# A change to a kernel

A Trainium2 kernel in raw Bass. Each change is traced through the code before it is run; then its result is given, and at the end why.

## The inputs

From the reference program:

~~~python
D_MODEL = 1024
BATCH = 1
SEQ = 512
DEPTH = 2
HEAD_DIM = 64
ROPE_DIMS = HEAD_DIM // 4
ROPE_THETA = 500000.0
Q_BLOCK = 128
CONV_W = 3
CONV_WIDTH = 512
DIFF_HEADS = 4
DIFF_V_DIM = 2 * HEAD_DIM
NSA_HEADS = 8
NSA_GROUPS = 2
NSA_HPG = NSA_HEADS // NSA_GROUPS
CMP_BLOCK = 32
CMP_STRIDE = 16
SEL_BLOCK = 64
SEL_TOPK = 16
N_LOCAL_SEL = 2
WINDOW = 512
PHI_HIDDEN = 128
BRANCH_WIDTH = 512
N_BRANCHES = 3
D_FF = 2816
ALPHA = (2 * DEPTH) ** 0.25
BETA = (8 * DEPTH) ** -0.25
LN_EPS = 1e-5
NEG = -1e30
BIG = 1e30
COL_SIZES = (CONV_WIDTH, CONV_WIDTH, CONV_WIDTH,
             DIFF_HEADS * 2 * HEAD_DIM, DIFF_HEADS * 2 * HEAD_DIM, DIFF_HEADS * DIFF_V_DIM,
             NSA_HEADS * HEAD_DIM, 6 * NSA_GROUPS * HEAD_DIM, N_BRANCHES * NSA_HEADS,
             N_BRANCHES * D_MODEL)
D_IN = sum(COL_SIZES)
SPLIT_POINTS = tuple(int(c) for c in np.cumsum(COL_SIZES)[:-1])
N_MIXERS = 2
N_A_LAYERS = (DEPTH + 1) // 2
N_B_LAYERS = DEPTH // 2
RMS_EPS = 1e-6
def setup_inputs(seed=0):
    out = dict(first_inputs(seed))
    for name, value in second_inputs(seed + 1).items():
        if name != "x":
            out[name + "_2"] = value
    return out
def setup_inputs(seed=0):
    import zlib
    import numpy as np
    out = dict(_drawn_inputs(seed))
    spreads = {}
    factors = {'diff_lambda': 2.957,
     'diff_subln': 6.569,
     'ffn_conv_b': 3.234,
     'a_gate_b_2': 8.0,
     'b_w1_2': 8.0,
     'b_w2_2': 8.0,
     'b_a0_2': 3.055,
     'b_a1_2': 3.023,
     'b_a2_2': 3.154,
     'b_gn_b_2': 8.0,
     'nsa_cmp_pos': 4.416,
     'a_conv_b_2': 3.256,
     'a_b_out_2': 3.48}
    for name, (base, spread) in spreads.items():
        noise = np.random.default_rng([zlib.crc32(name.encode()), seed]).standard_normal(out[name].shape)
        drawn = base * np.exp(spread * noise) if base else spread * noise
        out[name] = __import__('jax').numpy.asarray(drawn.astype(out[name].dtype))
    for name, factor in factors.items():
        out[name] = (out[name] * factor).astype(out[name].dtype)
    return out
~~~

## The kernel

This version passes the check below. Parts that the changes do not touch are left out, as marked.

~~~python
import concourse.bass as bass
from concourse import mybir
from concourse.alu_op_type import AluOpType as ALU
from contextlib import ExitStack
import math
import numpy as np
F32 = mybir.dt.float32
F32R = mybir.dt.float32r
ACT = mybir.ActivationFunctionType
AXX = mybir.AxisListType.X
P = 128
S = 512
D = 1024
KT = D // P
ST = S // P
DEPTH = 2
# ... lines 17 to 22 left out
NCMP = (S - CMP_BLOCK) // CMP_STRIDE + 1
DFF = 2816
FT = DFF // P
ALPHA = (2 * DEPTH) ** 0.25
LN_EPS = 1e-5
NEG = -1e30
SCALE = HD ** -0.5
RING = 4
CHUNK = 8 * P
C_Z, C_DV, C_VSG, C_PHI, C_MERGE, C_WO, C_UP, C_DOWN = 28, 4, 4, 4, 36, 8, 2 * FT, 24
# ... lines 33 to 37 left out
B_WO = B_MERGE + C_MERGE
B_UP = B_WO + C_WO
B_DOWN = B_UP + C_UP
CPL = B_DOWN + C_DOWN
Z_AB, Z_AC, Z_AV, Z_DQ, Z_DK, Z_NQ, Z_KC, Z_VC, Z_KS, Z_KW = 0, 4, 8, 12, 16, 20, 24, 25, 26, 27
# ... lines 43 to 49 left out
PCOL = {}
# ... lines 51 to 65 left out
MH, MT = 4, 2
# ... lines 67 to 75 left out
SUB = 32
C_LRU_IN, C_LRU_GATE, C_LRU_OUT = 16, 4, 8
# ... lines 78 to 85 left out
B_LRU = DEPTH * CPL
# ... lines 87 to 97 left out
SPLIT_RUNS = ((B_LRU, C_LRU_IN), (B_LRU_OUT, C_LRU_OUT + C_TAIL), (B_RWO, C_RWO + C_TAIL))
SPL = CPL - C_PHI
def n_split(c):
    if c < CPL:
        return c if c <= B_PHI else c - C_PHI
    return DEPTH * SPL + sum(min(max(c - b, 0), n) for b, n in SPLIT_RUNS)
HI0 = KT
SRC = {n: KT * i for i, n in enumerate(("lru_in", "lru_out", "q0", "o0", "up0", "rwo", "q1", "o1", "up1"))}
# ... lines 106 to 132 left out
def build(nc, a, out, stop=None):
    ctx = ExitStack()
    with ctx:
# ... lines 136 to 139 left out
        ps = ctx.enter_context(nc.psum_tensor("ps", [P, 8, 512], F32))
        def both(name, shape):
            base = -(-nc.sbuf_base // 32) * 32
# ... lines 143 to 147 left out
        def over(name, first, n, dt=F32):
# ... lines 149 to 151 left out
        X, XL = over("X", 0, KT), over("X_lo", 0, KT, F32R)
        AH = over("source_hi", 8, KT, F32R)
        XH, XHF = AH, AH.bitcast(F32)
        Z = over("Z", 16, 28)
# ... lines 156 to 161 left out
        def tiles(*parts):
            return [t[:, i, :] for t in parts for i in range(t.shape[1])]
        SWAP = over("SWAP", 68, 2)
# ... lines 165 to 167 left out
        YH = tiles(over("Y_hi_a", 28, 4, F32R), over("Y_hi", 16, 8, F32R))
        YLs = tiles(over("Y_lo_a", 44, 4, F32R), over("Y_lo_b", 24, 4, F32R), over("Y_lo_c", 36, 4, F32R))
        RS = sb("RS", [P, S])
# ... lines 171 to 174 left out
        T1 = over("T1", 60, KT)
# ... lines 176 to 178 left out
        N, NL = over("N", 56, KT), over("N_lo", 56, KT, F32R)
# ... lines 180 to 192 left out
        PAR = sb("PAR", [P, NPAR])
# ... lines 194 to 198 left out
        AM = sb("AM", [P, 2, 4, 4])
        LAM = sb("LAM", [P, 2 * HD + 8])
        MS = sb("MS", [P, 2, ST * DH])
        LE = sb("LE", [P, 2, 2, 2, P + 2])
        def cst(name):
            c, n = CCOL[name]
            return CST[:, c:c + n]
        def par(name, i=0, n=None):
            c, m = PCOL[name]
            return PAR[:, c + i:c + (m if n is None else i + n)]
# ... lines 209 to 213 left out
        x_ready = sem("x_ready")
        out_done = sem("out_done")
        zc = sem("zc")
# ... lines 217 to 243 left out
        mg = sem("mg")
        x1pre = sem("x1pre")
        x2pre = sem("x2pre")
        x1 = sem("x1")
        up_a = sem("up_a")
        up_c = sem("up_c")
# ... lines 250 to 260 stand in the diff
        MID = sb("MID", [P, 3, KT, RC])
        YC_ADD = LE[:].rearrange("p a b c t -> p (a b c t)")[:, 0:HPG * HD]
        MN = MEMT.rearrange("p t n -> p (t n)").rearrange("p (k s) -> p k s", k=KT)
        CST2 = CST2T.rearrange("p t n -> p (t n)")
        MK = Z[:, 8:12, :].rearrange("p k s -> p (k s)").rearrange("p (k s) -> p k s", k=KT)
        MV = Z[:, 12:16, :].rearrange("p k s -> p (k s)").rearrange("p (k n) -> p k n", k=2)
        MNH, MNL = [t.rearrange("p t n -> p (t n)").rearrange("p (k s) -> p k s", k=KT) for t in (MEM_HI, MEM_LO)]
# ... lines 268 to 284 left out
        PU = RS[:].rearrange("p (a q i) -> p a q i", a=2, q=QU)
# ... lines 286 to 303 left out
        def par2(name, i=0, n=None):
            c, m = P2COL[name]
            return PAR2[:, c + i:c + (m if n is None else i + n)]
# ... lines 307 to 325 left out
        MEM_FACTOR, MEM_FACTOR_T = SOLVE_TMP[:, 0:S2], MS[:, 0, 0:2]
        KEYS1 = Z[:, 24:28, :].rearrange("p k s -> p (k s)").rearrange("p (k s) -> p k s", k=KT)
        keys_moved = sem("keys_moved")
        lru_in = sem("lru_in")
# ... lines 330 to 335 left out
        scaled = sem("scaled")
# ... lines 337 to 339 left out
        src_hi, src_lo = sem("src_hi"), sem("src_lo")
# ... lines 341 to 348 left out
        kk = {k: sem(f"kk_{k}") for k in ("sum", "root", "cast", "done")}
# ... lines 350 to 359 left out
        def _(sp):
            for j in range(RING):
                sp.dma_start(ring[:, j, :], a["weights"][j]).then_inc(landed[j], 16)
                if j < 2:
                    half = slice(j * KT // 2, (j + 1) * KT // 2)
                    sp.dma_start(X[:, half, :], a["x"][:, half, :]).then_inc(x_in[j], 16)
            sp.dma_start(CST[:], a["cst"]).then_inc(cst_in, 16)
            sp.dma_start(PAR2[:], a["par2"]).then_inc(par2_in, 16)
# ... lines 368 to 372 left out
            for n in range(0, KT, 2):
                sp.wait_ge(xr2, 6 * KT + n + 2)
                sp.dma_start(out[:, n:n + 2, :], X[:, n:n + 2, :]).then_inc(out_done, 16)
            sp.wait_ge(out_done, KT // 2 * 16)
        @block.tensor
        def _(pe):
# ... lines 379 to 393 left out
            def first_quad(split, bank, hi, lo, ready, base, step=1, banks_free=None, lanes=RING - 1, before=None, skewed=False):
                def step_of(k, j):
                    pe.wait_ge(ready, base + step * (k + 1))
                    if k == 0:
                        pe.wait_ge(w_lo, split + (j + 1))
                        if banks_free is not None:
                            pe.wait_ge(banks_free[0], banks_free[1] + (j + 1))
                    ins = three(ps[:, bank + j, :], wh(j, k), wl(j, k), tile(hi, k), tile(lo, k), k == 0, k == KT - 1)
                    if k == KT - 1:
                        ins.then_inc(used, 1)
                if skewed:
                    for j in range(2):
                        for k in range(2):
                            step_of(k, j)
                    for j in range(2):
                        step_of(2, j)
                    for k in range(3):
                        step_of(k, 2)
                for k in range(3 if skewed else 0, KT):
                    if before is not None and k == before[0]:
                        before[1]()
                    for j in range(lanes):
                        step_of(k, j)
                for j in range(lanes, RING):
                    if banks_free is not None:
                        pe.wait_ge(banks_free[0], banks_free[1] + (j + 1))
                    product(split + j, j, bank + j, hi, lo)
            def product(split, j, bank, hi, lo, mid=None):
                pe.wait_ge(w_lo, split + 1)
                for k in range(KT):
                    if mid is not None and k == KT - 2:
                        mid()
                    ins = three(ps[:, bank, :], wh(j, k), wl(j, k), tile(hi, k), tile(lo, k), k == 0, k == KT - 1)
                ins.then_inc(used, 1)
            def tokens(split, j, part, n):
                pe.wait_ge(w_lo, split + 1)
                for t in range(ST):
                    for e in range(2):
                        k, c = 2 * part + e, slice(t * P, t * P + P)
                        ins = three(ps[:, t, 0:n], XH[:, k, c], XL[:, k, c], RH[:, j, e * 512:e * 512 + n],
# ... lines 434 to 440 stand in the diff
                pe.wait_ge(ln["dve"], at * LN_DVE + LN_SUM)
                mm(ps[:, 4, :], cst("mean"), RS[:], start=True, stop=False)
                pe.wait_ge(ln["qadd"], at * (KT - 3) + KT - 3)
                mm(ps[:, 5, :], cst("mean"), QSUM, start=True, stop=False)
            def sums_of(l, i, n):
                at, last = l * 2 + i, n == KT - 1
                pe.wait_ge(ln["xc"], at * KT + n + 1)
                ins = mm(ps[:, 4, :], cst("mean"), X[:, n, :], start=False, stop=last)
                if last:
                    ins.then_inc(ln["sums"], 1)
                pe.wait_ge(ln["act"], at * LN_ACT + n + 1)
# ... lines 452 to 457 stand in the diff
                if u > 0:
                    pe.wait_ge(at_exp, l * NU + u)
                for m in ((0, 1, 2, 3) if kind == "diff" else (0, 2, 1, 3)):
                    if kind == "diff":
                        h, o = 2 * which + m // 2, (m % 2) * HD
                        q, k = Z[o:o + HD, Z_DQ + h, qi * P:W], Z[o:o + HD, Z_DK + h, 0:W]
# ... lines 464 to 470 left out
            def turn(l, u, i):
# ... lines 472 to 480 left out
                elif U_CS <= u < U_SEL:
# ... lines 482 to 491 left out
            def values(l, u, i):
                kind, qi, which = UNITS[u]
                t = HEADS_BEFORE[u] + i
                if i == 0:
                    if u == 0:
                        pe.wait_ge(cs_step, l * CS_STEPS + 2)
                    elif U_CS <= u < U_SEL:
# ... lines 499 to 507 left out
                        h = 2 * which + i
                        o, v = ps[:, 6, i * P:i * P + P], DV[:, kb, h * P:h * P + P]
                    else:
                        c = kind * P + (i // 2) * HD
                        o, v = ps[:, 6, i * HD:i * HD + HD], VSG[:, kb, c:c + HD]
                    ins = mm(o, PT[:, t % 4, kb * P:kb * P + P], v, start=(kb == 0), stop=(kb == qi))
                ins.then_inc(at_av, 1)
# ... lines 515 to 521 stand in the diff
                        product(W0 + i * RING + j, j, j, XH, XL)
                def rotate(r0, r1):
                    for r in range(r0, r1):
                        if r > R_NQ:
                            pe.wait_ge(rope, l * NR + r - 1)
                        elif r >= 4:
                            pe.wait_ge(rope, l * NR + r - 3)
                        mm(ps[:, rot_bank(r), :], cst("rot"), Z[:, ROPE_TILES[r], :], start=True, stop=True).then_inc(rot, 1)
                pe.wait_ge(cst_in, 16)
                pe.wait_ge(const_r, 1)
                for q in range(Z_DQ // RING, C_Z // RING):
                    for j in range(RING):
                        pe.wait_ge(zc, l * C_Z + q * RING + (j + 1))
                        product(W0 + q * RING + j, j, j, XH, XL)
                        if q == C_Z // RING - 1 and j == 0:
                            pe.wait_ge(zc, l * C_Z + q * RING + RING)
                            rotate(R_KC, R_NQ)
                    if Z_DQ // RING < q < C_Z // RING - 1:
                        rotate((q - 1) * RING - Z_DQ, q * RING - Z_DQ)
                pe.wait_ge(zc, l * C_Z + C_Z + 4)
                for j in range(RING):
                    tokens(W0 + (B_VSG + j), j, j, VSG_N)
# ... lines 544 to 560 left out
                    ins = nc.tensor.transpose(ps[:, 6, kv * NB:kv * NB + NB], HB[:, kv, :], cst("ident")[0:NB, 0:NB])
# ... lines 562 to 584 left out
                        ins = nc.tensor.transpose(ps[0:NCMP, 4 + h // 4, (h % 4) * P:(h % 4) * P + P], CS[:, qi, h, :], cst("ident"))
# ... lines 586 to 614 left out
                        ins = nc.tensor.transpose(ps[:, c, t * P:t * P + P], YB[:, t, c, :], cst("ident"))
# ... lines 616 to 618 left out
                for c in range(4):
                    for t in range(ST):
                        ins = nc.tensor.transpose(ps[:, 4 + c, t * P:t * P + P],
                                                  YC[:, t, 2 * c:2 * c + 2, :].rearrange("p h d -> p (h d)"), cst("ident"))
                    ins.then_inc(ytr, 1)
                def branch(b, p, c):
                    pe.wait_ge(w_lo, W0 + (n_split(B_BR) + c + 1))
# ... lines 626 to 637 left out
                        branch(b, p, 4 * b + p)
                first_quad(W0 + n_split(B_WO), 0, MR, ML, y_lo, l * Y_N + 12, 1, (mg, l * 24 + 24), skewed=True)
                shift(l, 0)
                for j in range(RING):
                    pe.wait_ge(x1pre, l * RING + RING + (j + 1))
                    product(W0 + (n_split(B_WO) + RING + j), j, j, MR, ML)
# ... lines 644 to 650 stand in the diff
                        product(W0 + i * RING + (n_split(B_UP) + j), j, j, XH, XL)
                for i in range(2):
                    if i == 1:
                        shift(l, 1)
                    for n in range(4):
                        pe.wait_ge(up_c, l * C_UP + C_UP + n + 1)
                        pe.wait_ge(x2pre, l * RING + (i * RING + n + 1))
                        last = i == 1 and n == RING - 1
                        if last:
                            sums(l, 1)
                        for c in range(3):
                            f = 3 * n + c
                            pe.wait_ge(up_h, l * FT + min(8 * c + 8, FT) + 2)
                            pe.wait_ge(w_lo, W0 + (i * 12 + n_split(B_DOWN) + f + 1))
                            for k in range(8 * c, min(8 * c + 8, FT)):
                                if last and k == FT - 2:
                                    sums_of(l, 1, KT - 2)
                                ins = three(ps[:, n, :], wh(f % RING, k - 8 * c), wl(f % RING, k - 8 * c), FHR[:, k, :], FL[:, k, :],
# ... lines 669 to 674 stand in the diff
                pe.wait_ge(rms_sq, i * KT + KT)
                mm(ps[:, 5, :], cst("mean"), SQ2[(KT - 1) % 2], start=False, stop=True).then_inc(rms_var, 1)
            def mem_squares():
                pe.wait_ge(scaled, 4 + KT)
                pe.wait_ge(mem_y, 1)
                mm(ps[:, 5, 0:S2], cst("mean"), MSUM, start=True, stop=True)
                for t in range(2):
                    ins = mm(ps[:, 5, S2 + t:S2 + t + 1], MSUM[:, t * P:t * P + P], cst("mean")[:, 0:1], start=True, stop=True)
                ins.then_inc(rms_var, 1)
            def mem_keys(first, c, bank):
                arrived((first + c) // RING, c % RING)
# ... lines 686 to 695 stand in the diff
                if event is not None:
                    other = (bank + RING) % 8
                    for j in range(RING):
                        if j == 1:
                            pe.wait_ge(in_add, IN_AT[event] + 1)
                            mm(ps[:, other + 3, :], cst("mean"), SQX[:, 0, :], start=True, stop=True).then_inc(rms_var, 1)
                        if j == 3:
                            pe.wait_ge(rms_std, event + 1)
                        product(n_split(first) + RING + j, j, other + j, hi, lo)
                    done = 2
                    if tiles > 2 * RING:
                        for j in range(RING):
                            pe.wait_ge(free, base + RING + j + 1)
                            product(n_split(first) + 2 * RING + j, j, bank + j, hi, lo)
                        done = 3
                if third is not None:
                    third()
                if tiles > done * RING:
                    with pe.Fori(done, tiles // RING) as i:
                        for j in range(RING):
                            pe.wait_ge(free, i * RING + (base + j + 1))
                            product(i * RING + (n_split(first) + j), j, bank + j, hi, lo)
            def tail(l):
# ... lines 719 to 722 left out
                def values(c):
                    half, j = c // RING, c % RING
                    pe.wait_ge(w_lo, n_split(B + c + half * C_MQ) + 1)
# ... lines 726 to 733 left out
                gemm(B + RING, C_MQ, AH, NL, scaled, C_LRU_IN + l * KT, SRC[f"q{l}"], 0, 3 + 6 * l, skewed=True,
                     second=lambda: pe.wait_ge(mv, l * 4 + 2))
                pe.wait_ge(scaled, 4 + C_LRU_IN + l * KT + KT)
# ... lines 737 to 769 left out
                for c in range(KT):
                    h = c // MT
                    if c >= 4:
                        pe.wait_ge(src_lo, SRC[f"o{l}"] + c - 3)
# ... lines 774 to 776 left out
                gemm(B + B_MO, C_MO, AH, YL, t_ready, l * 32 + 8, SRC[f"o{l}"], 4)
                rms_out(4 + 6 * l)
                for h in range(2):
                    U = B + B_MFF + h * (C_HUP + C_HDN)
                    gemm(U, C_HUP, AH, NL, mup_r, l * F2T + h * HALF, SRC[f"up{l}"] if h == 0 else None, 4, 5 + 6 * l if h == 0 else None)
                    with pe.Fori(0, 2) as i:
                        for n in range(4):
                            pe.wait_ge(t_ready, i * 4 + (l * 32 + 16 + h * KT + n + 1))
                            for c in range(2):
                                j = (2 * n + c) % RING
                                pe.wait_ge(mup, l * F2T + h * HALF + 8 * c + 8)
                                pe.wait_ge(w_lo, i * 8 + (n_split(U + C_HUP) + 2 * n + c + 1))
                                for k in range(8):
                                    ins = three(ps[:, n, :], wh(j, k), wl(j, k), HR[:, 8 * c + k, :], HL[:, 8 * c + k, :],
# ... lines 791 to 797 stand in the diff
                arrived((B_LRU + C_LRU_IN + c) // RING, c)
                if c == 0:
                    pe.wait_ge(rms_std, 2)
                if c == 1:
                    pe.wait_ge(scaled, 4 + C_LRU_IN)
                if c >= 2:
# ... lines 804 to 814 left out
            gemm(B_LRU_OUT, C_LRU_OUT, AH, ZL2[:, 16:24, :], t_ready, 0, SRC["lru_out"], skewed=True)
# ... lines 816 to 885 left out
            def kk_cast(n):
                if n >= 2:
                    pe.wait_ge(kk["done"], n - 1)
                head_cast(4 + n % 2, n).then_inc(kk["cast"], 1)
            def diagonal_grams(n):
# ... lines 891 to 893 left out
                for c in range(RC):
                    for h in range(2):
                        rows, t = slice(h * HD, h * HD + HD), slice(c * P, c * P + P)
# ... lines 897 to 941 left out
                        ins = nc.tensor.transpose(ps[:, o, (2 * e + n) * P:(2 * e + n) * P + P], src[:, n0 + n, t], cst("ident"))
                ins.then_inc(rw["tr"], 1)
                for n in range(2):
                    ins = nc.tensor.transpose(ps[:, o + 1, n * P:n * P + P], VH[:, n0 + n, t], cst("ident"))
# ... lines 946 to 964 left out
                    ins = nc.tensor.transpose(ps[:, o + 2, q * P:q * P + P], X0[:, q, :], cst("ident"))
# ... lines 966 to 972 left out
            def inverse(u):
                B, o, n0, t, c = unit(u)
                pe.wait_ge(rw["xt0c"], u + 1)
                pe.wait_ge(rw["zc"], u + 1)
# ... lines 977 to 988 left out
            def right_upper(u):
# ... lines 990 to 993 left out
                right_side(u, slice(0, HD), True).then_inc(rw["p"], 1)
# ... lines 995 to 1000 left out
            def to_lower_half(u):
                B, o, n0, t, c = unit(u)
                rows = slice(HD, P)
# ... lines 1004 to 1015 left out
            def turn_output(u):
                B, o, n0, t, c = unit(u)
                bank = 4 * ((u + 1) % 2) + 3
# ... lines 1019 to 1022 left out
                    nc.tensor.transpose(ps[:, bank, n * P:n * P + P], YTOK[:, 2 * n:2 * n + 2, :].rearrange("p q i -> p (q i)"), cst("ident"))
# ... lines 1024 to 1067 left out
        def _(act):
# ... lines 1069 to 1075 left out
            def last_slot(quad):
                round_chunk(quad, RING - 1)
            def round_run(quad, before):
                act.wait_ge(used, before)
                for j in range(RING - 1):
                    round_chunk(quad, j)
            def squared(l, i, n):
                at = l * 2 + i
                if n == KT - 1:
                    av(JUNK[:], cst("eps"), ACT.Sqrt)
                act.wait_ge(ln["xc"], at * KT + n + 1)
                if n >= 2:
                    act.wait_ge(ln["qadd"], at * (KT - 3) + max(1, n - 2))
# ... lines 1089 to 1099 stand in the diff
                        act.wait_ge(s["y"], at * KT + n + 1)
                        av(X[:, n, :], X[:, n, :], ACT.Identity, bias=par(bias, n, 1)).then_inc(xr2, 1)
                        if n >= 1:
                            av(SQX[:, n - 1, :], X[:, n - 1, :], ACT.Square).then_inc(rms_sq, 1)
                        act.wait_ge(xr2, n + 1)
                        av(AH[:, n, :], X[:, n, :], ACT.Copy, scale=par2("ln", n, 1)).then_inc(src_hi, 1)
                    av(SQX[:, KT - 1, :], X[:, KT - 1, :], ACT.Square).then_inc(rms_sq, 1)
                else:
# ... lines 1108 to 1114 stand in the diff
            act.sem_inc(x2pre, 4)
            act.sem_inc(up_c, 4)
            act.sem_inc(up_h, 2)
            for free in (scaled, t_ready, mup_r, rkv):
                act.sem_inc(free, 4)
            for j in range(RING - 1):
                round_chunk(0, j)
                if j < 2:
                    act.wait_ge(x_in[j], 16)
                    for n in range(j * KT // 2, (j + 1) * KT // 2):
                        av(XH[:, n, :], X[:, n, :], ACT.Copy).then_inc(src_hi, 1)
            last_slot(0)
            act.wait_ge(cst_in, 16)
            for l in range(DEPTH):
                C, Q = l * CPL, l * (CPL // RING)
                act.wait_ge(x_ready, l * 16 + 16)
                act.dma_start(PAR[:], a["par"][l]).then_inc(par_in, 16)
                for j in range(RING):
# ... lines 1133 to 1135 left out
                    av(Z[:, j, :], ps[:, j, :], ACT.Copy).then_inc(zc, 1)
                with act.Fori(1, Z_NQ // RING) as i:
                    for j in range(RING):
                        act.wait_ge(used, C + i * RING + (j + 1))
                        ahead(Q + i, j)
                        av(Z[:, bass.ds(i * RING + j, 1), :], ps[:, j:j + 1, :], ACT.Copy).then_inc(zc, 1)
                for q, first in ((Z_NQ // RING, Z_KC), (Z_NQ // RING + 1, Z_NQ)):
                    for j in range(RING):
                        act.wait_ge(used, C + q * RING + (j + 1))
                        ahead(Q + q, j)
                        av(Z[:, first + j, :], ps[:, j, :], ACT.Copy).then_inc(zc, 1)
# ... lines 1147 to 1177 left out
                def exps(u):
# ... lines 1179 to 1182 left out
                    for m in range(4):
                        ins = av(PROB[:, (u % 2) * 4 + m, 0:W], ps[:, m, 0:W], ACT.Exp, bias=AM[:, u % 2, 1, m:m + 1],
                                 scale=SCALE, accum_out=AM[:, u % 2, 2, m:m + 1])
# ... lines 1186 to 1191 left out
                for u in range(NU):
# ... lines 1193 to 1200 left out
                    if u == 1:
                        act.wait_ge(cs_step, l * CS_STEPS + 3)
                        av(CS[:], CS[:], ACT.Exp, scale=SCALE).then_inc(cs_step, 1)
# ... lines 1204 to 1211 left out
                    if u == U_SEL + 8:
                        act.wait_ge(yb_step, l * 4 + 2)
                        av(MS[:, 1, :], MS[:, 0, :], ACT.Sqrt, bias=cst("eps"), scale=1.0 / P).then_inc(yb_step, 1)
# ... lines 1215 to 1239 left out
                def up(i, first):
                    for e in range(2):
                        act.wait_ge(up_h, l * FT + i * 2 + (e + 1))
                        for v in range(2):
                            j = 2 * e + v
                            act.wait_ge(used, C + B_UP + i * RING + (j + 1))
# ... lines 1246 to 1248 left out
                            av(T1[:, j, :], ps[:, j, :], ACT.Identity, bias=PAR[:, bass.ds(f + PCOL["up_b"][0], 1)],
                               scale=PAR[:, bass.ds(f + (PCOL["up_w"][0] + 2 * 2 * FT), 1)]).then_inc(up_a, 1)
                        act.wait_ge(up_c, l * C_UP + i * RING + (2 * e + 5))
                        av(T1[:, 4 + e, :], T1[:, 2 * e, :], ACT.Gelu).then_inc(up_g, 1)
# ... lines 1253 to 1266 left out
            def root(i, bank=5, cols=S):
                act.wait_ge(rms_var, i + 1)
                av(RS[:, 0:cols], ps[:, bank, 0:cols], ACT.Sqrt, bias=par2("rms_eps")).then_inc(rms_std, 1)
            def late_tiles(c):
                return () if c <= RING else range(2 * (c - RING - 1), 2 * (c - RING) + (c == KT)) if c <= KT else (c,)
            def split_in(residual, gain, first=0, end=KT + 1):
                for n in range(first, end):
                    if n < KT:
                        act.wait_ge(xr2, residual * KT + n + 1)
                        av(AH[:, n, :], X[:, n, :], ACT.Copy, scale=gain[:, n:n + 1]).then_inc(src_hi, 1)
                    if n >= 1:
                        av(SQX[:, n - 1, :], X[:, n - 1, :], ACT.Square).then_inc(rms_sq, 1)
            def gain(l, i):
# ... lines 1280 to 1314 left out
            def tail(l):
# ... lines 1316 to 1319 left out
                def values_copied(half):
                    for t in range(2):
                        av(MV[:, t, half * 512:half * 512 + 512], ps[:, 6 - 2 * half + t, :], ACT.Copy,
                           scale=MEM_FACTOR_T[:, t:t + 1]).then_inc(mv, 1)
# ... lines 1324 to 1339 left out
                def exps(qi):
# ... lines 1341 to 1343 left out
                    for h in range(MH):
                        ins = av(MP[:, qi % 2, h, :], ps[:, 2 * (qi % 2) + h // 2, (h % 2) * S2:(h % 2) * S2 + S2], ACT.Exp,
                                 bias=AM[:, qi % 2, 1, h:h + 1], scale=(MT * P) ** -0.5, accum_out=AM[:, qi % 2, 2, h:h + 1])
# ... lines 1347 to 1444 left out
            def lru_gates(c):
                act.wait_ge(used, B_LRU + C_LRU_IN + c + 1)
                for b in range(4):
                    n = (c // 2) * 4 + b
                    av((T if c % 2 else Y)[:, n, :], ps[:, 4 * ((c + 1) % 2) + b, :], ACT.Sigmoid,
                       bias=par2("gate_b", (c % 2) * KT + n, 1)).then_inc(lru_gate, 1)
# ... lines 1451 to 1455 left out
            for half in range(2):
                tiles = range(4 * half, 4 * half + 4)
# ... lines 1458 to 1515 left out
            def exps(n):
# ... lines 1517 to 1525 left out
                av(Y[:, 8 + n % 2, :], Y[:, n, :], ACT.Identity, scale=par2("k_a", n, 1), bias=GB[:, n:n + 1]).then_inc(rw["exp"], 1)
# ... lines 1527 to 1529 left out
            def diagonal(n):
# ... lines 1531 to 1533 left out
                for h in range(2):
                    for b in range(P // SUB):
                        rows = slice(b * SUB, b * SUB + SUB)
# ... lines 1537 to 1570 left out
            def bias(n):
                act.wait_ge(rw["bv"], n + 1)
                av(N[:, n, :], N[:, n, :], ACT.Identity, bias=par2("gn_b", n, 1)).then_inc(rw["bias"], 1)
# ... lines 1574 to 1593 left out
            def below_copied(u):
# ... lines 1595 to 1597 left out
                for b in range(2):
                    rows = slice(b * HD + SUB, b * HD + 2 * SUB)
                    ins = av(ZI[rows, :, b * HD:b * HD + SUB], z[rows, :, b, :], ACT.Copy)
                ins.then_inc(rw["zc"], 1)
# ... lines 1602 to 1605 left out
            def right_copied(u, rows, ready, done):
                B, o, n0, t = unit(u)
                act.wait_ge(rw[ready], u + 1)
                av(PU[rows, 0].rearrange("p (n h) i -> p n (h i)", n=2), ps[rows, o:o + 2, 0:P], ACT.Copy).then_inc(rw[done], 1)
            def solution_copied(u, rows, ready, done):
                B, o, n0, t = unit(u)
                act.wait_ge(rw[ready], u + 1)
                av(PU[rows, 1].rearrange("p q i -> p (q i)"), ps[rows, o + 2, 2 * P:4 * P], ACT.Copy).then_inc(rw[done], 1)
# ... lines 1614 to 1620 left out
            def output_root(u):
                act.wait_ge(rw["var"], u + 1)
                av(GN3, GN2, ACT.Sqrt, bias=par2("gn_eps"), scale=1.0 / HD).then_inc(rw["root"], 1)
            def output_high(u):
# ... lines 1625 to 1627 left out
                if u < 4 * (RC - 1):
                    ins.then_inc(rw["hi"], 1)
                else:
                    ins.then_inc(src_hi, 2)
# ... lines 1632 to 1636 left out
            for u in range(RU):
# ... lines 1638 to 1660 left out
                if u in (1, 2):
                    bias(2 * u + 2)
                    bias(2 * u + 3)
# ... lines 1664 to 1669 left out
            last_slot(B_RWO // RING)
            act.dma_start(MK, D3).then_inc(keys_moved, 16)
            av(MNH, MN, ACT.Copy).then_inc(mem_hi, 1)
            out_tiles(B_RWO, 8, gain(1, 1))
# ... lines 1674 to 1676 left out
        def _(dve):
            v = nc.vector
            tt, ts, stt = v.tensor_tensor, v.tensor_scalar, v.scalar_tensor_tensor
            def remainder(lo, whole, hi, done, each=1):
                tt(lo, whole, hi, ALU.subtract).then_inc(done, each)
            def layer_norm(l, i, gain, bias, done, each):
# ... lines 1683 to 1713 stand in the diff
                for n in range(RING):
                    dve.wait_ge(used, ready + each * (n + 1))
                    stt(X[:, n, :], xl[:, n, :], ALPHA, ps[:, n, :], ALU.mult, ALU.add).then_inc(done, 1)
                    dve.drain()
# ... lines 1718 to 1724 stand in the diff
                    tt(X[:, n, :], X[:, n, :], SHIFT, ALU.subtract).then_inc(s["xc"], 1)
                def squares(n):
                    dve.wait_ge(s["act"], at * LN_ACT + n + 1)
                    tt(QSUM, SQ[0] if n == 1 else QSUM, SQ[n % 2], ALU.add).then_inc(s["qadd"], 1)
                def ahead_of(n):
                    stt(X[:, n, :], xl[:, n, :], ALPHA, SHIFT, ALU.mult, ALU.subtract)
                    dve.drain()
                    stt(X[:, n, :], XHF[:, n, :], ALPHA, X[:, n, :], ALU.mult, ALU.add)
                dve.drain()
                tt(RS[:], X[:, 0, :], X[:, 1, :], ALU.add)
                squares(1)
                ahead_of(RING)
                for n in (2, 3):
                    dve.drain()
                    tt(RS[:], RS[:], X[:, n, :], ALU.add)
                    squares(n)
                for n in range(RING, KT):
                    dve.drain()
                    dve.wait_ge(used, ready + each * (n + 1))
                    tt(X[:, n, :], X[:, n, :], ps[:, n - RING, :], ALU.add).then_inc(s["xc"], 1)
# ... lines 1745 to 1801 left out
            for n in range(KT):
                dve.wait_ge(src_hi, n + 1)
                remainder(XL[:, n, :], X[:, n, :], XHF[:, n, :], x_ready, 2)
            dve.wait_ge(cst_in, 16)
            v.tensor_copy(MASK[:, 0:P], cst("ident"))
            v.tensor_copy(MASK[:, P:2 * P], cst("maskneg")).then_inc(const_r, 1)
            for l in range(DEPTH):
# ... lines 1809 to 1815 left out
                dve.wait_ge(zc, l * C_Z + 4 + Z_DQ)
# ... lines 1817 to 1840 left out
                for kv in range(2):
                    for half in range(2):
                        p0 = PCOL["pos"][0] + kv * CMP_BLOCK + half * CMP_STRIDE
                        for g in range(NG):
                            for odd in range(2):
                                r = slice(odd * HD, odd * HD + HD)
                                src = Z[r, Z_KC + kv, :] if g == odd else SWAP[r, kv, :]
                                src = src.rearrange("p (n e two) -> p n e two", e=8, two=2)[:, half:half + NCMP, :, odd]
# ... lines 1849 to 1874 left out
                def compressed_maxima():
                    v.tensor_reduce(CM[:, 0, :], csf, AXX, ALU.max)
                    dve.drain()
                    tt(csf, csf, CM[:, 0, :].unsqueeze(2).to_broadcast([P, ST * NH, NCMP]), ALU.subtract).then_inc(cs_step, 1)
# ... lines 1879 to 1919 left out
                for c in range(8):
                    dve.wait_ge(y_hi, l * Y_N + 4 + c + 1)
                    hi = YH[4 + c].bitcast(F32)
# ... lines 1923 to 2005 left out
            def gain(l, i):
# ... lines 2007 to 2085 left out
            e, u, d, low = LRU[:, 1, :], LRU[:, 2, :], LRU[:, 0, :], LAM[:, 0:KT]
# ... lines 2087 to 2126 left out
            for half in range(2):
                tiles = range(4 * half, 4 * half + 4)
# ... lines 2129 to 2231 left out
            def solve(i, first, end):
                m = SOLVE[:, i]
                for s in range(first, end):
# ... lines 2235 to 2237 left out
                    rows, cols = SUB - 1 - s, s + 1
# ... lines 2239 to 2283 left out
            def gated(u):
                B, o, n0, t, c = unit(u)
                bank = 4 * ((u + 1) % 2) + 3
# ... lines 2287 to 2301 left out
            def state(u):
# ... lines 2303 to 2306 left out
                for h in (0, HD):
                    rows = slice(h, h + HD)
# ... lines 2309 to 2314 left out
            def state_in(u):
                B, o, n0, t, c = unit(u)
                for h in range(2):
                    rows = slice(h * HD, h * HD + HD)
# ... lines 2319 to 2353 left out
        def _(pool):
# ... lines 2355 to 2361 left out
            for l in range(DEPTH):
                W0 = l * SPL
# ... lines 2364 to 2373 left out
            nc.gpsimd.tensor_copy(ZI, cst("ident").unsqueeze(1).to_broadcast([P, QU, P]))
# ... lines 2375 to 2377 left out
            for u in range(RU):
# ... lines 2379 to 2383 left out
                for b in range(P // SUB):
                    rows = slice(b * SUB, b * SUB + SUB)
# ... lines 2386 to 2388 left out
            first, n = SPLIT_RUNS[2]
# ... lines 2390 to 2437 left out
def second_weights(i):
    lin = lambda w: _chunks(_blocks(w, KT))
    zeros = lambda n: np.zeros((n, P, CHUNK), np.float32)
    def rows(w):
        return [_rows(w[:, h * 512:h * 512 + 512]) for h in range(2)]
    def tail(l):
# ... lines 2444 to 2446 left out
        first, second = rows(kv[:, D:])
# ... lines 2448 to 2521 left out
~~~

## The check

Each version is built for the chip and then run in the instruction-level simulator with its race detector on. The run must end, and the outputs must be finite and agree with the reference within bounds. A version can fail by a data race, a semaphore race, a deadlock, NaN or inf, wrong values, a read of memory that it has not written, or a refusal by the build. The simulator fills memory that was never written with NaN and refuses most reads of bytes that still belong to an earlier tile.

## Change 1, to the kernel above

~~~diff
--- before.py
+++ after.py
@@ -250,11 +250,12 @@
         up_g = sem("up_g")
         up_h = sem("up_h")
         ln = {k: sem(f"ln_{k}") for k in ("dve", "xc", "qadd", "sums", "act", "y", "hi")}
-        LN_DVE, LN_FIRST, LN_SUM, LN_VAR = 3, 1, 2, 3
-        LN_SHIFT, LN_MEAN, LN_SQMEAN = 1, 2, 3
-        LN_ACT, LN_MCOPY, LN_MSQ, LN_STD = KT + 3, KT + 1, KT + 2, KT + 3
+        LN_DVE, LN_FIRST, LN_SUM, LN_VAR, LN_ROOT = 4, 1, 2, 3, 4
+        LN_SUMS, LN_SHIFT, LN_MEAN, LN_SQMEAN, LN_SPREAD = 4, 1, 2, 3, 4
+        LN_SCALE = 2.0 ** -20
+        LN_ACT, LN_MSQ, LN_STD = KT + 2, KT + 1, KT + 2
         SQ = [T1[:, 4, :], T1[:, 5, :]]
-        QSUM, SHIFT, MEAN = T1[:, 6, :], T1[:, 7, :], T1[:, 7, :]
+        QSUM, SHIFT = T1[:, 6, :], T1[:, 7, :]
         JUNK = sb("JUNK", [P, 1])
         PAR2 = sb("PAR2", [P, NPAR2])
         LRU = sb("LRU", [P, 4, KT])
@@ -434,7 +435,7 @@
                                     RL[:, j, e * 512:e * 512 + n], k == 0, k == KT - 1)
                 ins.then_inc(used, 1)
             def shift(l, i):
-                pe.wait_ge(ln["dve"], (l * 2 + i) * 3 + LN_FIRST)
+                pe.wait_ge(ln["dve"], (l * 2 + i) * LN_DVE + LN_FIRST)
                 mm(ps[:, 4, :], cst("mean"), X[:, 0, :], start=True, stop=True).then_inc(ln["sums"], 1)
             def sums(l, i):
                 at = l * 2 + i
@@ -452,6 +453,12 @@
                 ins = mm(ps[:, 5, :], cst("mean"), SQ[n % 2], start=False, stop=last)
                 if last:
                     ins.then_inc(ln["sums"], 1)
+            def spread(l, i):
+                pe.wait_ge(ln["dve"], (l * 2 + i) * LN_DVE + LN_ROOT)
+                for b in range(ST):
+                    rows = slice(b * 32, b * 32 + 1)
+                    ins = mm(ps[:, 6, b * P:b * P + P], cst("mean")[rows, :], RS[rows, 0:P], start=True, stop=True)
+                ins.then_inc(ln["sums"], 1)
             def scores(l, u):
                 kind, qi, which = UNITS[u]
                 W = (qi + 1) * P
@@ -515,7 +522,7 @@
             for l in range(DEPTH):
                 Q = l * (CPL // RING)
                 W0 = l * SPL
-                first_quad(W0, 0, XH, XL, x_ready, l * 16, 2, (zc, l * C_Z), 2 if l == 0 else RING - 1)
+                first_quad(W0, 0, XH, XL, x_ready, l * 16, 2, (zc, l * C_Z), 2 if l == 0 else RING)
                 with pe.Fori(1, Z_DQ // RING) as i:
                     for j in range(RING):
                         pe.wait_ge(zc, l * C_Z + i * RING + (j + 1))
@@ -644,7 +651,8 @@
                 sums(l, 0)
                 sums_of(l, 0, KT - 2)
                 sums_of(l, 0, KT - 1)
-                first_quad(W0 + n_split(B_UP), 0, XH, XL, x1, l * KT, 1, (up_c, l * C_UP))
+                spread(l, 0)
+                first_quad(W0 + n_split(B_UP), 0, XH, XL, x1, l * KT, 1, (up_c, l * C_UP), RING)
                 with pe.Fori(1, C_UP // RING) as i:
                     for j in range(RING):
                         pe.wait_ge(up_c, l * C_UP + i * RING + (j + 1))
@@ -669,6 +677,7 @@
                                             k == 0, k == FT - 1)
                             ins.then_inc(used, 1)
                 sums_of(l, 1, KT - 1)
+                spread(l, 1)
             def rms_out(i):
                 pe.wait_ge(out_add, OUT_AT[i] * (KT - 2) + KT - 2)
                 mm(ps[:, 5, :], cst("mean"), QS, start=True, stop=False)
@@ -686,10 +695,10 @@
                 for k in range(KT):
                     ins = mm(ps[:, bank, (c % 2) * S2:(c % 2) * S2 + S2], w(c % RING, k), MN[:, k, :], start=(k == 0), stop=(k == KT - 1))
                 ins.then_inc(used, 1)
-            def gemm(first, tiles, hi, lo, free, base, src, bank=0, event=None, before=None, skewed=False, second=None, third=None):
+            def gemm(first, tiles, hi, lo, free, base, src, bank=0, event=None, before=None, skewed=False, second=None, third=None, lanes=RING - 1):
                 done = 0
                 if src is not None:
-                    first_quad(n_split(first), bank, hi, lo, src_lo, src, 1, (free, base), before=before, skewed=skewed)
+                    first_quad(n_split(first), bank, hi, lo, src_lo, src, 1, (free, base), lanes, before, skewed)
                     done = 1
                 if second is not None:
                     second()
@@ -791,7 +800,7 @@
                                                 c == 0 and k == 0, c == 1 and k == 7)
                                 ins.then_inc(used, 1)
                 rms_out(6 + 6 * l)
-            gemm(B_LRU, C_LRU_IN, AH, NL, scaled, 0, SRC["lru_in"], 0, 0, third=mem_squares)
+            gemm(B_LRU, C_LRU_IN, AH, NL, scaled, 0, SRC["lru_in"], 0, 0, third=mem_squares, lanes=RING)
             for c in range(C_LRU_GATE):
                 half = c // 2
                 pe.wait_ge(lru_dve, LRU_CONV + 4 * half + 4)
@@ -1089,11 +1098,11 @@
                 av(SQ[n % 2], X[:, n, :], ACT.Square).then_inc(ln["act"], 1)
             def layer_norm(l, i, bias, following):
                 s, at = ln, l * 2 + i
-                act.wait_ge(s["sums"], at * 3 + LN_MEAN)
-                av(MEAN, ps[:, 4, :], ACT.Copy).then_inc(s["act"], 1)
+                act.wait_ge(s["sums"], at * LN_SUMS + LN_MEAN)
                 av(SQ[KT % 2], ps[:, 4, :], ACT.Square).then_inc(s["act"], 1)
-                act.wait_ge(s["dve"], at * 3 + LN_VAR)
-                av(RS[:], QSUM, ACT.Sqrt, bias=cst("eps")).then_inc(s["act"], 1)
+                act.wait_ge(s["dve"], at * LN_DVE + LN_VAR)
+                av(RS[:, 0:P], QSUM[:, 0:P], ACT.Sqrt, scale=LN_SCALE).then_inc(s["act"], 1)
+                last_slot(following)
                 if at == 2 * DEPTH - 1:
                     act.wait_ge(par2_in, 16)
                     for n in range(KT):
@@ -1108,7 +1117,6 @@
                     for n in range(KT):
                         act.wait_ge(s["y"], at * KT + n + 1)
                         av(XH[:, n, :], X[:, n, :], ACT.Identity, bias=par(bias, n, 1)).then_inc(s["hi"], 1)
-                last_slot(following)
             act.sem_inc(zc, 4)
             act.sem_inc(mg, 4)
             act.sem_inc(x1pre, 4)
@@ -1683,31 +1691,37 @@
                 s, at = ln, l * 2 + i
                 def less(*tiles):
                     for n in tiles:
-                        tt(X[:, n, :], X[:, n, :], MEAN, ALU.subtract)
-                dve.wait_ge(s["act"], at * LN_ACT + LN_MCOPY)
+                        tt(X[:, n, :], X[:, n, :], ps[:, 4, :], ALU.subtract)
+                def low(n):
+                    if at == 2 * DEPTH - 1:
+                        dve.wait_ge(src_hi, HI0 + SRC["lru_in"] + n + 1)
+                        stt(NL[:, n, :], X[:, n, :], par2("ln", n, 1), XHF[:, n, :], ALU.mult, ALU.subtract).then_inc(src_lo, 1)
+                    else:
+                        dve.wait_ge(s["hi"], at * KT + n + 1)
+                        stt(XL[:, n, :], X[:, n, :], par(bias, n, 1), XHF[:, n, :], ALU.add, ALU.subtract).then_inc(done, each)
+                dve.wait_ge(s["act"], at * LN_ACT + LN_MSQ)
+                dve.wait_ge(s["sums"], at * LN_SUMS + LN_SQMEAN)
+                for b in range(ST):
+                    rows, t = slice(b * 32, b * 32 + 32), slice(b * P, b * P + P)
+                    ins = stt(QSUM[rows, 0:P], ps[rows, 5, t], LN_EPS, SQ[KT % 2][rows, t], ALU.add, ALU.subtract)
+                ins.then_inc(s["dve"], 1)
                 less(0)
-                dve.wait_ge(s["act"], at * LN_ACT + LN_MSQ)
-                dve.wait_ge(s["sums"], at * 3 + LN_SQMEAN)
-                tt(QSUM, ps[:, 5, :], SQ[KT % 2], ALU.subtract).then_inc(s["dve"], 1)
+                dve.wait_ge(s["act"], at * LN_ACT + LN_STD)
+                v.reciprocal(RS[:, 0:P], RS[:, 0:P]).then_inc(s["dve"], 1)
                 less(1)
-                dve.wait_ge(s["act"], at * LN_ACT + LN_STD)
-                v.reciprocal(RS[:], RS[:])
                 if at == 2 * DEPTH - 1:
                     dve.wait_ge(par2_in, 16)
+                dve.wait_ge(s["sums"], at * LN_SUMS + LN_SPREAD)
                 for t in range(KT + 1):
                     dve.drain()
+                    if t == 1:
+                        low(0)
                     if t < KT:
-                        stt(X[:, t, :], X[:, t, :], par(gain, t, 1), RS[:], ALU.mult, ALU.mult).then_inc(s["y"], 1)
-                    if 2 <= t + 1 < KT:
-                        less(t + 1)
-                    if t >= 1 and at == 2 * DEPTH - 1:
-                        n = t - 1
-                        dve.wait_ge(src_hi, HI0 + SRC["lru_in"] + n + 1)
-                        stt(NL[:, n, :], X[:, n, :], par2("ln", n, 1), XHF[:, n, :], ALU.mult, ALU.subtract).then_inc(src_lo, 1)
-                    elif t >= 1:
-                        n = t - 1
-                        dve.wait_ge(s["hi"], at * KT + n + 1)
-                        stt(XL[:, n, :], X[:, n, :], par(bias, n, 1), XHF[:, n, :], ALU.add, ALU.subtract).then_inc(done, each)
+                        stt(X[:, t, :], X[:, t, :], par(gain, t, 1), ps[:, 6, :], ALU.mult, ALU.mult).then_inc(s["y"], 1)
+                    if 2 <= t + 2 < KT:
+                        less(t + 2)
+                    if t >= 2:
+                        low(t - 1)
             def whole_residual(l, i, ready, each, done):
                 s, at = ln, l * 2 + i
                 xl = XL.bitcast(F32)
@@ -1718,7 +1732,7 @@
                     ins = stt(X[:, n, :], XHF[:, n, :], ALPHA, X[:, n, :], ALU.mult, ALU.add)
                     if n == 0:
                         ins.then_inc(s["dve"], 1)
-                dve.wait_ge(s["sums"], at * 3 + LN_SHIFT)
+                dve.wait_ge(s["sums"], at * LN_SUMS + LN_SHIFT)
                 ts(SHIFT, ps[:, 4, :], float(KT), None, ALU.mult)
                 dve.drain()
                 for n in range(RING):
~~~

### Trace

1. Hunks in order.
 - Names: `LN_DVE` 3→4, new `LN_SUMS` = 4, `LN_ROOT`, `LN_SPREAD`, `LN_SCALE` = 2^-20. `LN_ACT` becomes KT+2. `MEAN` is gone.
 - PE: `shift` counts by `LN_DVE`. New `spread` does four one-row matmuls into bank 6 and increments `sums`.
 - PE: the layer `first_quad` gets `lanes` RING when l > 0. `spread(l, 0)` precedes the up quad, which also gets RING. `spread(l, 1)` ends the layer.
 - PE: `gemm` passes `lanes`, and `B_LRU` uses RING.
 - ACT: the mean copy is gone, Sqrt covers `RS[:, 0:P]`, and `last_slot` moves before the `hi` loop.
 - DVE: `less` reads bank 4, the variance is packed by quadrant, the gain step reads bank 6, and the low parts are reordered. `LN_SHIFT` is counted by `LN_SUMS`.

2. Counts per norm.
 - `dve`: `n == 0` in `whole_residual` gives 1, the sum 2 (its incrementing line is left out; the constant `LN_SUM` is unchanged), the packed stt 3, the reciprocal 4.
 - `sums`: shift 1, mean 2, square mean 3, spread 4.
 - `act`: eight squares, then the mean square 9, then std 10, equal to KT+2.
 - For at = 1 the waits are `sums` 4+1, 4+2, 4+3, 4+4 and `dve` 4+1 to 4+4. All printed waits use the new strides, so the counts agree.

3. Is the arithmetic preserved? `ps[:, 5, :]` and `ps[:, 4, :]` carry the same value on every partition, because the stationary operand is the mean matrix. The sums cover 8 tiles of 128 partitions, so its entries are 1/1024 = 2^-10. The packed stt gives `(ps5 + LN_EPS) - mean²` for tokens 128b..128b+127 on partitions 32b..32b+31. Sqrt with scale 2^-20 gives 2^-10·std, and the reciprocal gives 1024/std. One row times 2^-10 yields 1/std on all 128 output partitions. For b = 3, `rows` = 96:97 and the columns are 384:512. The four blocks cover 512 columns. Epsilon is added once, as it was through `bias=cst("eps")`.

4. Operand legality. The packed stt has one PSUM input (bank 5) and one SBUF input (`SQ[0]`), with starts 0/32/64/96 matching the output. `less` and the gain step each have one PSUM tensor plus SBUF, and the par column is a pointer scalar. The Trainium skill's PSUM page allows one PSUM tensor input per VectorE instruction, so these stand. Sqrt without a bias has the same form as `av(JUNK[:], cst("eps"), ACT.Sqrt)`.

5. Are `spread`'s matmuls legal? lhsT is [1,128] and rhs [1,128], both at partition 32b, with output [128,128]. The skill's TensorE page lists row positions 0/32/64/96, so start 96 is allowed there. However, the four matmuls sit in different row tiles and write one bank over all quadrants. The skill's PSUM page says TensorE writes from different row tiles of one tiling mode into one bank × quadrant can collide on silicon. Nothing waits between the four. The columns are disjoint and the bytes never overlap, so an address-based race check has no conflicting pair; whether the simulator checks row tiles is not shown. `start=True` clears bits in the whole bank, but none of the four accumulates, so no data is lost. This stays the open risk.

6. Who else holds bank 6? Before `spread(l, 0)` the WO quad waited on `(mg, l * 24 + 24)` and used banks 0..3, and the sums used 4 and 5. The tenants before that are partly left out. Before `spread(l, 1)` the up and down products use 0..3. Afterwards, the up quad waits for x1 up to l·8+8. The last such increment is in `low(7)`, behind the gain step for t = 7 on DVE, and nothing printed rewrites bank 6 before it. In the last norm, `gemm` writes banks 4..7 only after `first_quad` has waited for all eight `src_lo`. Again `low(7)` is behind every read of banks 4 and 6.

7. Bank 4 is now read live by `less`. ACT's Square reads it first, and `less(0)` comes after the `LN_MSQ` wait. PE next writes bank 4 only after the low parts, as in step 6. DVE reads bank 5 after `LN_SQMEAN`, when PE has finished it. PE then writes only bank 6, whose DVE reads wait for `LN_SPREAD`. No two engines meet in one bank.

8. SBUF overwrites.
 - QSUM is rewritten by the packed stt. PE read it in `sums`, before `LN_SQMEAN`.
 - ACT writes `SQ[0]` after `LN_MEAN`. PE's n = 6 read of `SQ[0]` precedes the n = 7 bank-4 matmul, and the TensorE page states matmuls complete in program order.
 - `RS[:, 0:P]` is written after PE's RS matmul, by way of `LN_VAR`. The reciprocal waits for `LN_STD`, and `spread` for `LN_ROOT`. All 128 partitions of that range are filled.
 - QSUM to ACT passes through `dve` 3, incremented on the last of four queued DVE writes. DVE's queue is strict FIFO, and the held rule separates instructions that change start quadrant: each write starts in a new quadrant, so it begins after the previous one finished.

9. DVE loop by hand. `less(0)` and `less(1)` come before it.
 - t=0: drain, y0, `less(2)`.
 - t=1: drain, `low(0)`, y1, `less(3)`.
 - t=2: drain, y2, `less(4)`, `low(1)`.
 - t=5: y5, `less(7)`, `low(4)`.
 - t=7: y7, `low(6)`. t=8: drain, `low(7)`.

 Every tile is centred at least one drain before its gain step. Low parts run 0..7 once each, so `done` counts as before. X and XL start at the same slot, so `low(n)` overwrites X in place; its `s["hi"]` wait follows ACT's read. In the last norm NL occupies slots 56..63, clear of SQ and QSUM at 64..66.

10. Could four lanes deadlock? At k = 0 PE needs `w_lo` for slot 3, which needs `last_slot(following)`. ACT now runs it before the `hi` loop, so it does not depend on PE's quad. Does it overwrite slot 3 too early? It follows the `LN_VAR` wait. VAR follows the square mean, which needs `xc` 8, and DVE gave that after `used` reached `ready + each*8`. The old products are finished. Slot 3's DMA and the `w_lo` producer are in left-out lines.

11. Is the wait chain acyclic? PE sums → ACT Square → DVE pack → ACT Sqrt → DVE reciprocal → PE spread → DVE y0 → ACT hi → `low(0)` → PE quad. ACT's `last_slot` needs only landed weights. `low(0)` at t = 1 needs only y0. It is acyclic.

12. Lane arguments. `gemm` passes `lanes, before, skewed` in the signature's order. The up call's ninth argument is `lanes`. Bank 3 waits on `zc` l·28+4, `up_c` l·44+4 or `scaled` 4, which the initial increments of 4 allow. `used` still rises in order j = 0..3 at k = 7.

13. Weighing. No certain fault was found. The riskiest access is `spread` writing bank 6 from four row tiles. Disjoint columns and one PE queue keep its values right, and the `LN_SPREAD` wait orders the reader. The remaining doubt is a row-tile collision check, or a builder rule about start 96. The forecast is a pass.

Verdict before the run: it passes the check (chance of passing: 75 in 100).

### Result

The version failed with a data race.

~~~text
PsumBankConflict: PSUM bank conflict (core 0): PE WRITE(ps) and the earlier PE WRITE(ps) both use PSUM bank 6, partitions 0-31, and nothing orders them: the earlier instruction is PE instruction #2701 and engine PE is only synchronized with PE instructions through #2700. PSUM collision: two Tensor Engine matmuls from different row tiles (stationary operands at SBUF partitions 0 and 32, tiling mode 32x128) write the same PSUM bank quadrant (partitions 0-127 and 0-127) without ordering. The PE array runs different row tiles of one tiling mode concurrently; on trn2 this is NRT error 1004 (PSUM_COLLISION) at 4 or more fp32 columns per matmul and silently wrong sums at 1-2 columns.
Prior Instruction I-3266 :  PE Matmult wait:S[ln_dve]>=4 out=[dt.float32@ps_set+3072:[[4096, 128], [1, 128]]] in=[dt.float32@RS_set:[[512, 1], [1, 128]], dt.float32@CST_set+384:[[1785, 1], [1, 128]]] start_tensor_calc=True stop_tensor_calc=True tile_size=(32, 128) tile_position=(0, 0) 
Current Instruction I-3267 :  PE Matmult out=[dt.float32@ps_set+3200:[[4096, 128], [1, 128]]] in=[dt.float32@RS_set+16384:[[512, 1], [1, 128]], dt.float32@CST_set+57504:[[1785, 1], [1, 128]]] start_tensor_calc=True stop_tensor_calc=True tile_size=(32, 128) tile_position=(32, 0) 
~~~

## Trying a fix

Step 5 found it. Instructions I-3266 and I-3267 are `spread`'s b = 0 and b = 1: stationary rows at partitions 0 and 32, bank 6, columns 0 and 128. PE is synchronized only through #2700, so each block needs a wait on its predecessor's completion.

~~~diff
--- before.py
+++ after.py
@@ -252,5 +252,5 @@
         ln = {k: sem(f"ln_{k}") for k in ("dve", "xc", "qadd", "sums", "act", "y", "hi")}
         LN_DVE, LN_FIRST, LN_SUM, LN_VAR, LN_ROOT = 4, 1, 2, 3, 4
-        LN_SUMS, LN_SHIFT, LN_MEAN, LN_SQMEAN, LN_SPREAD = 4, 1, 2, 3, 4
+        LN_SUMS, LN_SHIFT, LN_MEAN, LN_SQMEAN, LN_SPREAD = 3 + ST, 1, 2, 3, 3 + ST
         LN_SCALE = 2.0 ** -20
         LN_ACT, LN_MSQ, LN_STD = KT + 2, KT + 1, KT + 2
@@ -458,6 +458,7 @@
                 for b in range(ST):
                     rows = slice(b * 32, b * 32 + 1)
-                    ins = mm(ps[:, 6, b * P:b * P + P], cst("mean")[rows, :], RS[rows, 0:P], start=True, stop=True)
-                ins.then_inc(ln["sums"], 1)
+                    if b > 0:
+                        pe.wait_ge(ln["sums"], (l * 2 + i) * LN_SUMS + LN_SQMEAN + b)
+                    mm(ps[:, 6, b * P:b * P + P], cst("mean")[rows, :], RS[rows, 0:P], start=True, stop=True).then_inc(ln["sums"], 1)
             def scores(l, u):
                 kind, qi, which = UNITS[u]
~~~

Each of the four matmuls now increments `sums`, and the next waits for that count, so no two row tiles are in flight on bank 6. A norm makes 3 + 4 = 7 increments; every printed wait scales by `LN_SUMS`, and DVE waits for all seven. Each new increment follows the wait before it. The risk left is a later fault hidden until now, for example in the earlier `last_slot`, which rests on left-out lines. Chance of passing: 83 in 100.

The patched version passed the check.

The run confirms that a wait for b > 0 closes the bank 6 collision and that the earlier `last_slot` and the new lanes pass with it; the patched version was not run on a chip. It cures the fault and keeps the change, giving up only the overlap of the four spread matmuls.

## Why change 1 failed

The deciding rule is on the Trainium skill's PSUM page: different row tiles of one tiling mode may not write one bank × quadrant unordered, and disjoint columns do not help. Before the change the norm had no `spread`: the whole of `RS` was computed on every partition, and its mean matmuls contracted all 128 rows. A chip would be harmed: the page gives error 1004 at 4 or more fp32 columns, and these matmuls have 128.

The trace in hindsight. Step 5 visited the right lines, quoted the right rule and left the risk open. Its clause "the bytes never overlap, so an address-based race check has no conflicting pair" holds only for a check by bytes, and the check that ran also tests row tiles. The unit of conflict is bank × quadrant, and `slice(b * 32, b * 32 + 1)` with the single destination bank 6 was printed, so the collision could be foreseen on every layer norm.

The false step is 13, which dismissed that risk with "Disjoint columns and one PE queue keep its values right" and forecast a pass. Matmuls of different row tiles of one tiling mode run concurrently, and software has to order those that write one bank × quadrant. In-order completion, which step 8 used for operand reuse, does not keep their PSUM writes apart. The counts of step 2 held in the failing version; the patched version raises `LN_SUMS` and `LN_SPREAD` to 7. Step 13's doubt about a builder rule for start 96 was not borne out: the patched version keeps that start and passed.

To carry over. When a change adds matmuls on few rows at different start partitions (0, 32, 64, 96), treat each as a separate row tile and check that no two of them write the same PSUM bank × quadrant without an ordering; disjoint columns do not count as separation.
